# A change to a kernel

A Trainium2 kernel in raw Bass. Each change is traced through the code before it is run; then its result is given, and at the end why.

## The inputs

From the reference program:

~~~python
D_MODEL = 1024
BATCH = 1
SEQ = 256
DEPTH = 1
DEC_BATCH = 1
DEC_SEQ = 512
PAST_LEN = 128
DIFF_HEADS = 4
DIFF_HEAD_DIM = 64
DIFF_WIDTH = DIFF_HEADS * 2 * DIFF_HEAD_DIM
NA_HEADS = 8
NA_HEAD_DIM = 64
NA_WIDTH = NA_HEADS * NA_HEAD_DIM
GRID_W = 64
NA_WIN_ROWS = 8
NA_WIN_COLS = 16
NA_QCB = NA_WIN_COLS
NA_KCB = 2 * NA_WIN_COLS
NA_NCB = GRID_W // NA_QCB
GATE_WIDTH = 2 * D_MODEL
IN_SPLITS = [DIFF_WIDTH, 2 * DIFF_WIDTH, 3 * DIFF_WIDTH, 3 * DIFF_WIDTH + NA_WIDTH, 3 * DIFF_WIDTH + 2 * NA_WIDTH, 3 * DIFF_WIDTH + 3 * NA_WIDTH]
IN_WIDTH = 3 * DIFF_WIDTH + 3 * NA_WIDTH + GATE_WIDTH
T5_BUCKETS = 32
T5_MAX_DIST = 128
Q_BLOCK = 128
N_EXPERTS = 16
EXPERT_FF = 2816
CAPACITY_FACTOR = 2
EPS = 1e-6
kernel_name = "hybrid_diffattn_natten_ec_encoder"
_drawn_inputs = setup_inputs
def setup_inputs(seed: int = 0) -> dict:
    key = jax.random.key(seed)
    ks = jax.random.split(key, 24)
    f32 = jnp.float32
    def nrm(k, shape, scale):
        return scale * jax.random.normal(k, shape, f32)
    def gain(k, shape):
        return 1.0 + 0.02 * jax.random.normal(k, shape, f32)
    return {
        "x_prompt": nrm(ks[0], (BATCH, SEQ, D_MODEL), 1.0),
        "x_sample": nrm(ks[1], (DEC_BATCH, DEC_SEQ, D_MODEL), 1.0),
        "norm1_g": gain(ks[2], (DEPTH, D_MODEL)),
        "w_in": nrm(ks[3], (DEPTH, D_MODEL, IN_WIDTH), D_MODEL ** -0.5),
        "diff_q_norm": gain(ks[4], (DEPTH, DIFF_HEAD_DIM)),
        "diff_k_norm": gain(ks[5], (DEPTH, DIFF_HEAD_DIM)),
        "lambda_q1": nrm(ks[6], (DEPTH, DIFF_HEAD_DIM), 0.1),
        "lambda_k1": nrm(ks[7], (DEPTH, DIFF_HEAD_DIM), 0.1),
        "lambda_q2": nrm(ks[8], (DEPTH, DIFF_HEAD_DIM), 0.1),
        "lambda_k2": nrm(ks[9], (DEPTH, DIFF_HEAD_DIM), 0.1),
        "diff_subln_g": gain(ks[10], (DEPTH, 2 * DIFF_HEAD_DIM)),
        "rel_bias": nrm(ks[11], (T5_BUCKETS, DIFF_HEADS), 0.2),
        "na_q_norm": gain(ks[12], (DEPTH, NA_HEAD_DIM)),
        "na_k_norm": gain(ks[13], (DEPTH, NA_HEAD_DIM)),
        "na_rpb": nrm(ks[14], (DEPTH, NA_HEADS, 2 * NA_WIN_ROWS - 1, 2 * NA_WIN_COLS - 1), 0.2),
        "w_branch_diff": nrm(ks[15], (DEPTH, DIFF_WIDTH, D_MODEL), DIFF_WIDTH ** -0.5),
        "w_branch_na": nrm(ks[16], (DEPTH, NA_WIDTH, D_MODEL), NA_WIDTH ** -0.5),
        "w_out": nrm(ks[17], (DEPTH, D_MODEL, D_MODEL), D_MODEL ** -0.5),
        "norm2_g": gain(ks[18], (DEPTH, D_MODEL)),
        "w_router": nrm(ks[19], (DEPTH, D_MODEL, N_EXPERTS), D_MODEL ** -0.5),
        "w_expert_gate": nrm(ks[20], (DEPTH, N_EXPERTS, D_MODEL, EXPERT_FF), D_MODEL ** -0.5),
        "w_expert_up": nrm(ks[21], (DEPTH, N_EXPERTS, D_MODEL, EXPERT_FF), D_MODEL ** -0.5),
        "w_expert_down": nrm(ks[22], (DEPTH, N_EXPERTS, EXPERT_FF, D_MODEL), EXPERT_FF ** -0.5),
    }
def setup_inputs(seed=0):
    import zlib
    import numpy as np
    out = dict(_drawn_inputs(seed))
    spreads = {}
    factors = {'norm1_g': 2.838,
     'diff_q_norm': 4.521,
     'diff_k_norm': 3.909,
     'lambda_q1': 3.732,
     'lambda_k2': 8.0,
     'diff_subln_g': 4.205,
     'na_q_norm': 8.0,
     'na_k_norm': 8.0,
     'na_rpb': 2.69,
     'norm2_g': 3.677}
    for name, (base, spread) in spreads.items():
        noise = np.random.default_rng([zlib.crc32(name.encode()), seed]).standard_normal(out[name].shape)
        drawn = base * np.exp(spread * noise) if base else spread * noise
        out[name] = __import__('jax').numpy.asarray(drawn.astype(out[name].dtype))
    for name, factor in factors.items():
        out[name] = (out[name] * factor).astype(out[name].dtype)
    return out
~~~

## The kernel

This version passes the check below. Parts that the changes do not touch are left out, as marked.

~~~python
import math
from contextlib import ExitStack
import concourse.bass as bass
from concourse import mybir
P = 128
D = 1024
SP_, SS = 256, 512
N = SP_ + SS
NT = N // P
KD = D // P
HW = 512
FF = 2816
E = 16
HF = FF // 2
QF = FF // 4
QC = QF // 2
FT = HF // P
CP, CS = 2 * SP_ // E, 2 * SS // E
CAP = CP + CS
EPS = 1e-6
LAM0 = 0.8 - 0.6 * math.exp(0.0)
BW = 896
NA_ROWS = 15
GROUPS = [(0, 2), (2, 4)]
# ... lines 25 to 28 left out
ALU = mybir.AluOpType
ACT = mybir.ActivationFunctionType
AX = mybir.AxisListType
C_ID, C_MASK, C_TOK, C_SLOT, C_POW = 0, 128, 192, 198, 262
C_W = C_POW + 64
UNIT = 4 * 512
CHUNKS = []
for _stage, _kinds in (("pd", ("q", "k", "v")), ("pn", ("q", "k", "v")),
                       ("g", ("gate_d0", "br_d0", "gate_d1", "br_d1", "gate_n0", "br_n0", "gate_n1", "br_n1")),
                       ("o", ("out0", "out1"))):
    for _kind in _kinds:
        _at = CHUNKS[-1][2] + CHUNKS[-1][3] if CHUNKS else 0
        CHUNKS.append((_stage, _kind, _at, 1 if _kind[:2] == "br" else 2))
UNITS = CHUNKS[-1][2] + CHUNKS[-1][3]
START_EARLY = 5
XU = []
for _q in range(4):
    XU += [("gate", _q, 0), ("gate", _q, 1)]
    if _q == 2:
        XU += [("down", 0, _c) for _c in range(4)]
    XU += [("up", _q, 0), ("up", _q, 1)]
XU += [("down", 1, _c) for _c in range(4)]
NXU = len(XU)
XUNIT = 3 * D
DT = [(0, 2), (2, 3), (5, 3), (8, 3)]
HR = [(0, 5), (5, 3), (8, 3)]
RAWS, SPLITS = 4, 3
def after(kind, part, c=1):
    return XU.index((kind, part, c))
MISC = {after("gate", 1): [("hidden", 0)], after("gate", 2, 0): [("hidden", 1)], after("gate", 2): [("hidden", 2)],
        after("gate", 3, 0): [("hidden", 3)], after("up", 3): [("tokens", 0)],
        after("down", 1, 0): [("hidden", 4)], after("down", 1, 1): [("hidden", 5), ("tokens", 1)]}
for _j, _w in enumerate([_w for _w in range(2, NXU) if _w not in MISC][:12]):
    MISC[_w] = [("scatter", _j)]
USES = [(w, m) for w in sorted(MISC) for m in MISC[w]]
NU = len(USES)
PRE = 2
NH_ = sum(m[0] != "scatter" for _, m in USES)
def use_no(kind, i):
    return [m for _, m in USES].index((kind, i))
def encoder(nc, x_prompt, x_sample, norm1_g, w_in, diff_q_norm, diff_k_norm, lambda_q1, lambda_k1, lambda_q2,
            lambda_k2, diff_subln_g, rel_bias, na_q_norm, na_k_norm, na_rpb, w_branch_diff, w_branch_na, w_out,
            norm2_g, w_router, w_expert_gate, w_expert_up, w_expert_down, consts, t5_onehot, y_prompt, y_sample):
    ctx = ExitStack()
    with ctx:
        BASE = -(-nc.sbuf_base // 64) * 64
        def at(name, off, cols, parts=P, dt=F32):
            return nc.alloc_sbuf_tensor_at(name, [parts, cols], dt, offset=BASE + 4 * off)[:, :]
        def sem(name):
            return ctx.enter_context(nc.semaphore(name))
# ... lines 79 to 89 left out
        hTh = at("hT_high", 7104, 6144, dt=F32R).rearrange("p (k n) -> p k n", k=KD)
        hTl = at("hT_low", 13248, 6144, dt=F32R).rearrange("p (k n) -> p k n", k=KD)
# ... lines 92 to 95 left out
        kT = [at(f"kT{r}", off, 3072).rearrange("p (c n) -> p c n", c=4) for r, off in enumerate((34752, 49280))]
# ... lines 97 to 105 left out
        t5b = at("t5b", 44992, 1024, 4)
        t5t = at("t5t", 47808, 4, 32)
        napad = at("napad", 47872, 128, 120)
        t5h = at("t5h", 48000, 1024, 32)
        lamv = at("lamv", 49024, 256).rearrange("p (v d) -> p v d", v=4)
# ... lines 111 to 119 left out
        G = at("G", 27072, 4 * E * 64, dt=BF16).rearrange("p (b e s) -> p b e s", b=4, e=E)
        rk = at("rk", 29120, 96).rearrange("p (t e) -> p t e", t=NT)
        R = at("R", 29216, 192).rearrange("p (t e c) -> p t e c", t=NT, c=2)
# ... lines 123 to 155 left out
        gains = small[:, 120:128]
# ... lines 157 to 161 left out
        PS = ctx.enter_context(nc.psum_tensor("PS", [P, 8, 512], F32))
        t5_dram = nc.dram_tensor("t5_dram", [4, 1024], F32, kind="Internal").ap()
        na_dram = nc.dram_tensor("na_dram", [120, 128], F32, kind="Internal").ap()
        t5_rep = nc.dram_tensor("t5_rep", [4, P, 1024], F32, kind="Internal").ap()
        na_rep = nc.dram_tensor("na_rep", [8, 64, NA_ROWS * 128], F32, kind="Internal").ap()
        t_dram = nc.dram_tensor("t_dram", [N, D], F32, kind="Internal").ap()
        s_x = [sem(f"x_loaded{t}") for t in range(NT)]
        s_cst = sem("constants_loaded")
        s_lamv = sem("lambdas_loaded")
        s_tab = sem("tables_loaded")
        s_nz = sem("na_pad_zeroed")
        s_kz = sem("keys_zeroed")
        s_nt = sem("na_table_in_pad")
        s_tm = sem("t5_rows_ready")
        s_tc = sem("t5_rows_in_sbuf")
# ... lines 177 to 187 left out
        w_split = sem("unit_split_ready")
        w_prod = sem("unit_tile_products")
        x_loaded = [sem(f"x_unit_loaded{b}") for b in range(RAWS)]
        x_high = sem("x_unit_high_ready")
# ... lines 192 to 194 left out
        def S(stage, name):
            k = f"{stage}_{name}"
            if k not in sems:
                sems[k] = sem(k)
            return sems[k]
        chain_count = [0]
        def xsrc(a, b, t):
            return a[t * P:(t + 1) * P, :] if t < 2 else b[(t - 2) * P:(t - 1) * P, :]
        def items(heads):
            return [(h, qt, t0, nt) for h in range(heads) for (t0, nt) in GROUPS for qt in range(nt)]
        ATT = {"diff": items(4), "na": items(8)}
        HPI = NT
        def stage_done(eng, k):
            eng.wait_ge(s_pha, k)
            eng.wait_ge(s_phd, k)
        def product_done(eng, chunk, t):
            eng.wait_ge(w_prod, NT * (chunk[2] + chunk[3] - 1) + t + 1)
        OUT = UNITS - 4
        def out_done(eng, t, c):
            eng.wait_ge(w_prod, NT * OUT + 4 * t + 2 * c + 2)
        def split_slot(n):
            return (wh_o[:, n - OUT - 2], wl_o[:, n - OUT - 2]) if n >= OUT + 2 else (wh[:, n % 2], wl[:, n % 2])
        def unit_width(w):
            return DT[XU[w][2]][1] * D if XU[w][0] == "down" else 4 * QF
        block = ctx.enter_context(nc.Block())
        @block.sync
        def _(sp):
            for t in range(NT):
                sp.dma_start(xv[:, t, :], xsrc(x_prompt, x_sample, t)).then_inc(s_x[t], 16)
            def src_of(stage, kind, u):
                if kind[:2] == "br":
                    src, c0 = {"d": w_branch_diff, "n": w_branch_na}[kind[3]], 512 * int(kind[4])
                elif stage == "o":
                    src, c0 = w_out, 512 * int(kind[3])
                elif stage == "g":
                    src, c0 = w_in, 6 * HW + {"d": 0, "n": D}[kind[5]] + 512 * int(kind[6])
                else:
                    src, c0 = w_in, HW * ({"pd": 0, "pn": 3}[stage] + "qkv".index(kind))
                return src[u * 512:(u + 1) * 512, c0:c0 + 512].rearrange("(k p) c -> p k c", p=P)
            for stage, kind, u0, nu in CHUNKS:
                for u in range(u0, u0 + nu):
                    if u >= 2:
                        sp.wait_ge(w_split, u - 1)
                    sp.dma_start(wraw[:, u % 2], src_of(stage, kind, u - u0)).then_inc(w_loaded[u % 2], 16)
                if kind == "out0":
                    sp.wait_ge(S("g", "yn_t"), NT)
                    for t in range(NT):
                        sp.dma_start(xv[:, t, :], xsrc(x_prompt, x_sample, t)).then_inc(s_x[t], 16)
            gate_src = w_expert_gate.rearrange("e (k p) f -> e p k f", p=P)
            up_src = w_expert_up.rearrange("e (k p) f -> e p k f", p=P)
            down_src = w_expert_down.rearrange("e (f p) d -> e p f d", p=P)
            stage_done(sp, 6)
            sp.wait_ge(S("o", "m_t"), 2 * NT)
            with sp.Fori(0, E) as e:
                for w, (kind, q, c) in enumerate(XU):
                    sp.wait_ge(x_split, e * NXU + w + 1)
                    b = w % RAWS
                    if kind == "down":
                        f0, nf = DT[c]
                        src = down_src[e, :, q * FT + f0:q * FT + f0 + nf, :]
                        dst = xraw[:, b, 0:nf * D].rearrange("p (f d) -> p f d", f=nf)
                    else:
                        src = (gate_src if kind == "gate" else up_src)[e, :, 4 * c:4 * c + 4, q * QF:(q + 1) * QF]
                        dst = xraw[:, b, 0:4 * QF].rearrange("p (k f) -> p k f", k=4)
                    sp.dma_start(dst, src).then_inc(x_loaded[b], 16)
            for t in range(NT):
                sp.wait_ge(S("x", "last_added"), 2 * t + 2)
                sp.dma_start(xsrc(y_prompt, y_sample, t), xv[:, t, :]).then_inc(S("x", "stored"), 16)
            sp.wait_ge(S("x", "stored"), 16 * NT)
        @block.gpsimd
        def _(pool):
# ... lines 266 to 269 left out
            def rsqrt(out, in_, w, wait, val, done):
                pool.wait_ge(wait, val)
                nc.gpsimd.tensor_tensor(out, in_, mhalf[:, 0:w], ALU.pow).then_inc(done, 1)
# ... lines 273 to 275 left out
            pool.dma_start(na_dram, napad).then_inc(s_scr, 16)
            pool.wait_ge(s_tc, 1)
            pool.dma_start(t5_dram, t5b).then_inc(s_scr, 16)
            pool.wait_ge(s_scr, 32)
            t5_src = bass.AP(t5_dram.tensor, 0, [[1024, 4], [0, P], [1, 1024]])
# ... lines 281 to 301 left out
            def mask_bias(nh):
                b = nh % 2
                pool.wait_ge(s_b[b], 32 * (nh // 2 - 2) + 64)
                v = bias[:, b, :].rearrange("p (j k) -> p j k", j=14)
                nc.gpsimd.tensor_tensor(v, v, mask.unsqueeze(1).to_broadcast((P, 14, 64)), ALU.add).then_inc(s_bm, 1)
            def norm_rs(stage, jobs, w):
                for j in range(jobs):
                    rsqrt(rs[:, j % 4, 0:w], ss[:, j % 4, 0:w], w, S(stage, "ss"), j + 1, S(stage, "rs"))
# ... lines 310 to 323 left out
            pool.wait_ge(S("o", "m_t"), 2 * NT)
            pool.dma_start(g2b, norm2_g.to_broadcast((P, D))).then_inc(S("rt", "g2"), 16)
            for t in range(NT):
                rsqrt(nrs[:, t:t + 1], nss[:, t:t + 1], 1, S("n2", "ss"), t + 1, S("n2", "rs"))
                pool.wait_ge(S("n2", "hn"), t + 1)
                pool.dma_start(t_dram[t * P:(t + 1) * P, :], tn[:, t % 2, :]).then_inc(S("n2", f"stored{t % 2}"), 16)
            nc.gpsimd.iota(iota_tok, pattern=[[1, N]], base=0, channel_multiplier=0,
                           allow_small_or_imprecise_dtypes=True).then_inc(S("x", "iota"), 1)
            pool.wait_ge(S("n2", "stored0"), 48)
            pool.wait_ge(S("n2", "stored1"), 48)
            pool.wait_ge(S("rt", "tables"), 1)
            for e in range(E + 1):
                if e == 1:
                    pool.wait_ge(S("x", "misc"), PRE)
                elif e > 1:
                    pool.wait_ge(S("x", "misc"), PRE + NU * (e - 2) + use_no("tokens", 1) + 1)
                col = min(e, E - 1) + 1
                pool.indirect_dma_start(xe, None, t_dram, bass.IndirectOffsetOnAxis(ap=idxi[:, col:col + 1], axis=0)
                                        ).then_inc(S("x", "xe"), 16)
            pool.wait_ge(S("x", "xe"), 16 * (E + 1))
        @block.tensor
        def _(pe):
            mm = nc.tensor.matmul
            pe.sem_inc(x_used, SPLITS)
            pe.wait_ge(s_cst, 32)
            pe.wait_ge(s_tab, 32)
            for b in range(2):
                i = mm(PS[0:4, 6 + b, :], t5t, t5h[:, b * 512:(b + 1) * 512], start=True, stop=True)
            i.then_inc(s_tm, 1)
            def split_product(out, sh, sl, mh, ml, first, last):
                mm(out, sh, mh, start=first, stop=False)
                mm(out, sh, ml, start=False, stop=False)
                return mm(out, sl, mh, start=False, stop=last)
            for t in range(NT):
                pe.wait_ge(S("n1", "hn"), t + 1)
                for q in range(2):
                    j = 2 * t + q
                    if j >= 4:
                        pe.wait_ge(S("n1", "tev"), j - 3)
                    for k in range(4):
                        i = nc.tensor.transpose(PS[:, j % 4, k * P:(k + 1) * P],
                                                hn[:, t % 2, (4 * q + k) * P:(4 * q + k + 1) * P], ident)
                    i.then_inc(S("n1", "tr"), 1)
            def transposes(stage, jt, src, done):
                if jt >= 2:
                    pe.wait_ge(S(stage, "tev"), jt - 1)
                for c in range(4):
                    i = nc.tensor.transpose(PS[:, 6 + jt % 2, c * P:(c + 1) * P], src[:, c * P:(c + 1) * P], ident)
                i.then_inc(S(stage, done), 1)
            def chunk_steps(chunks):
                return [(c, u, t) for c in range(len(chunks)) for u in range(chunks[c][3]) for t in range(NT)]
            def chunk_product(chunks, c, u, t, sh, sl, bank_free):
                stage, kind, u0, nu = chunks[c]
                n = u0 + u
                if t == 0:
                    pe.wait_ge(w_split, n + 1)
                if u == 0:
                    bank_free(c, t)
                for k in range(4):
                    i = split_product(PS[:, t, :], sh[:, 4 * u + k, t * P:(t + 1) * P],
                                      sl[:, 4 * u + k, t * P:(t + 1) * P], wh[:, n % 2, k], wl[:, n % 2, k],
                                      u == 0 and k == 0, u == nu - 1 and k == 3)
                i.then_inc(w_prod, 1)
            def after_attention(br, t):
                pe.wait_ge(S(br, "biased" if t < 4 else "aT"), len(ATT[br]))
            def project(stage, before):
                chunks = [c for c in CHUNKS if c[0] == stage]
                steps = chunk_steps(chunks)
                if before is None:
                    stage_done(pe, 1)
                def bank_free(c, t):
                    if c > 0:
                        pe.wait_ge(S(stage, "pused"), NT * (c - 1) + t + 1)
                    elif before is not None:
                        after_attention(before, t)
                done_at, jt = [], 0
                for n, (c, u, t) in enumerate(steps):
                    if before is None or n >= START_EARLY:
                        chunk_product(chunks, c, u, t, hTh, hTl, bank_free)
                    if u == 1 and c < 2:
                        done_at.append(n)
                    while jt < len(done_at) and n >= done_at[jt] + 2:
                        if jt == 0 and before is not None:
                            pe.wait_ge(S(before, "out"), len(ATT[before]))
                        pe.wait_ge(S(stage, "qn"), jt + 1)
                        transposes(stage, jt, qn[:, jt % 2, :], "tr")
                        jt += 1
            def attend(br, stage, following):
                pe.wait_ge(S(stage, "tev"), 2 * NT)
                pe.wait_ge(S(stage, "pused"), 2 * NT + 4)
                chunks = [c for c in CHUNKS if c[0] == following]
                L = ATT[br]
# ... lines 416 to 453 left out
            project("pd", None)
            pe.wait_ge(s_kz, 2)
            attend("diff", "pd", "pn")
            project("pn", "diff")
            attend("na", "pn", "g")
            chunks = [c for c in CHUNKS if c[0] == "g"]
            def g_bank_free(c, t):
                if c > 0:
                    kind = chunks[c - 1][1]
                    pe.wait_ge(S("g", "sig" if kind[:4] == "gate" else "mul"), NT * ((c - 1) // 2) + t + 1)
                else:
                    after_attention("na", t)
            def transpose_merged(j):
                t, q = j % NT, j // NT
                if j == 0:
                    pe.wait_ge(S("g", "tev"), 2 * NT)
                    pe.wait_ge(S("g", "mul"), 3 * NT)
                elif j >= NT:
                    pe.wait_ge(S("g", "mul"), 3 * NT + t + 1)
                if j >= 2:
                    pe.wait_ge(S("o", "tev"), j - 1)
                for k in range(4):
                    i = nc.tensor.transpose(PS[:, 6 + j % 2, k * P:(k + 1) * P],
                                            mm_[:, t, (4 * q + k) * P:(4 * q + k + 1) * P], ident)
                i.then_inc(S("o", "m_t"), 1)
            for n, (c, u, t) in enumerate(chunk_steps(chunks)):
# ... lines 480 to 489 left out
                if kind[:2] == "br" and u == 0 and t == 0:
                    pe.wait_ge(S("g", "tev"), NT if kind[3] == "d" else 2 * NT)
                sh, sl = (yTh, yTl) if kind[:2] == "br" else (hTh, hTl)
                if n >= START_EARLY:
# ... lines 494 to 497 left out
            pe.wait_ge(S("g", "mul"), 3 * NT + 4)
            def out_product(t, c):
                if t >= 2:
                    pe.wait_ge(S("o", "added"), 2 * (t - 2) + c + 1)
                for u in range(2):
                    n = OUT + 2 * c + u
                    if t == 0:
                        pe.wait_ge(w_split, n + 1)
                    if c == 0:
                        pe.wait_ge(S("o", "tev"), u * NT + t + 1)
                    uh, ul = split_slot(n)
                    for k in range(4):
                        i = split_product(PS[:, 2 * (t % 2) + c, :], hTh[:, 4 * u + k, t * P:(t + 1) * P],
                                          hTl[:, 4 * u + k, t * P:(t + 1) * P], uh[:, k], ul[:, k],
                                          u == 0 and k == 0, u == 1 and k == 3)
                    i.then_inc(w_prod, 1)
            def transpose_normed(t):
                pe.wait_ge(S("n2", "hn"), t + 1)
                for q in range(2):
                    j = 2 * t + q
                    if j >= 2:
                        pe.wait_ge(S("n2", "tev"), j - 1)
                    for k in range(4):
                        i = nc.tensor.transpose(PS[:, 4 + q, k * P:(k + 1) * P],
                                                tn[:, t % 2, (4 * q + k) * P:(4 * q + k + 1) * P], ident)
                    i.then_inc(S("n2", "tr"), 1)
            def router_logits(t):
                pe.wait_ge(S("n2", "tev"), 2 * t + 2)
                for k in range(KD):
                    i = mm(PS[:, 6, t * E:(t + 1) * E], tT[:, t % 2, k, :], wrt_v[:, k, :],
                           start=k == 0, stop=k == KD - 1)
                i.then_inc(S("rt", "logits"), 1)
            pe.wait_ge(S("rt", "wrt"), 16)
            for t in range(NT + 2):
                if t < NT:
                    out_product(t, 0)
                if t >= 2:
                    router_logits(t - 2)
                if t < NT:
                    out_product(t, 1)
                if 1 <= t <= NT:
                    transpose_normed(t - 1)
            pe.wait_ge(S("rt", "aff"), 1)
            for t in range(NT):
                i = nc.tensor.transpose(PS[0:E, t // 4, (t % 4) * P:(t % 4 + 1) * P], aff[:, t, :], ident)
            i.then_inc(S("rt", "affT"), 1)
            pe.wait_ge(S("rt", "rank"), 1)
            for t in range(NT):
                i = nc.tensor.transpose(PS[:, 7, t * E:(t + 1) * E], cumT[:, t * P:(t + 1) * P], ident[0:E, 0:E])
            i.then_inc(S("rt", "rkT"), 1)
            for t in range(NT):
                if t == 0:
# ... lines 550 to 555 left out
                for e in range(E):
                    i = mm(PS[p0:p0 + w, 3 if smp else 2, 6 * e:6 * e + 6], G[:, t % 4, e, 0:w],
                           R3[:, t, e].rearrange("p m c -> p (m c)"),
                           start=(t == first and e == 0), stop=t == last, skip_group_check=True)
                i.then_inc(S("rt", "slots"), 1)
            def transpose_tokens(q):
                for k in range(4):
                    i = nc.tensor.transpose(PS[:, 6 + q % 2, k * CAP:(k + 1) * CAP],
                                            xe[:, (4 * q + k) * P:(4 * q + k + 1) * P], ident[0:CAP, 0:CAP])
                i.then_inc(S("x", "misc"), 1)
            def scatter(j, bank):
                t, half = divmod(j, 2)
                lhs = scat[:, t * P:(t + 1) * P]
                cols = slice(half * 512, (half + 1) * 512)
                mm(PS[:, bank, :], lhs, yeh[:, cols], start=True, stop=False)
                mm(PS[:, bank, :], lhs, yel[:, cols], start=False, stop=True).then_inc(S("x", "misc"), 1)
            stage_done(pe, 7)
            pe.wait_ge(S("x", "xe"), 16)
# ... lines 574 to 633 left out
        def _(act):
            a_ = nc.scalar.activation
            unit = [0]
            def split_units(upto):
                while unit[0] < min(upto, UNITS):
                    n = unit[0]
                    act.wait_ge(w_loaded[n % 2], 16 * (n // 2 + 1))
                    if n >= OUT + 2:
                        act.wait_ge(s_phd, 6)
                    elif n >= 2:
                        act.wait_ge(w_prod, NT * (n - 1))
                    a_(split_slot(n)[0], wraw[:, n % 2], ACT.Copy).then_inc(w_high, 1)
                    unit[0] += 1
            for dst, src, done in ((cst, consts, s_cst), (g1b, norm1_g.to_broadcast((P, D)), s_cst),
                                   (t5h, t5_onehot, s_tab), (t5t, rel_bias, s_tab)):
                act.dma_start(dst, src).then_inc(done, 16)
            for i, lv in enumerate((lambda_q1, lambda_k1, lambda_q2, lambda_k2)):
                act.dma_start(lamv[:, i, :], lv.to_broadcast((P, 64))).then_inc(s_lamv, 16)
            for col, g, w in ((0, diff_q_norm, 64), (1, diff_k_norm, 64), (2, diff_subln_g, 128), (3, na_q_norm, 64),
                              (4, na_k_norm, 64)):
                for r in range(P // w):
                    act.dma_start(gains[r * w:(r + 1) * w, col:col + 1],
                                  g.rearrange("a d -> d a")).then_inc(s_lamv, 16)
            for t in range(NT):
                act.wait_ge(s_x[t], 16)
                if t > 0:
                    act.wait_ge(S("n1", "sq"), t)
                a_(junk, xv[:, t, :], ACT.Square, accum_out=nss[:, t:t + 1]).then_inc(S("n1", "sq"), 1)
            act.wait_ge(s_tm, 1)
            a_(t5b, PS[0:4, 6:8, :].rearrange("p b n -> p (b n)"), ACT.Copy).then_inc(s_tc, 1)
            for t in range(NT):
                for q in range(2):
                    j = 2 * t + q
                    act.wait_ge(S("n1", "tr"), j + 1)
                    a_(hTh[:, 4 * q:4 * q + 4, t * P:(t + 1) * P],
                       PS[:, j % 4, :].rearrange("p (k n) -> p k n", k=4), ACT.Copy).then_inc(S("n1", "high"), 1)
            split_units(2)
            act.wait_ge(S("n1", "high"), 2 * NT)
            act.sem_inc(s_pha, 1)
            act.wait_ge(s_lam, 1)
            a_(lam[:, 2:4], lam[:, 0:2], ACT.Exp).then_inc(s_lae, 1)
            def square(stage, j, src):
                if j >= 2:
                    act.wait_ge(S(stage, "ss"), j - 1)
                a_(sq[:, j % 2, :], src, ACT.Square).then_inc(S(stage, "sq"), 1)
            def evac_t(stage, jt, g0):
                c, t = divmod(jt, NT)
                act.wait_ge(S(stage, "tr"), jt + 1)
                src = PS[:, 6 + jt % 2, :].rearrange("p (c n) -> p c n", c=4)
                gain = gains[:, g0 + c:g0 + c + 1]
                if c == 0:
                    i = a_(qT[:, :, t * P:(t + 1) * P], src, ACT.Copy, scale=gain)
                else:
                    for r in range(2):
                        rows = slice(64 * r, 64 * r + 64)
                        i = a_(kT[r][rows, :, t * P:(t + 1) * P], src[rows], ACT.Copy, scale=gain[rows])
                i.then_inc(S(stage, "tev"), 1)
            def project(stage, g0):
                chunks = [c for c in CHUNKS if c[0] == stage]
                jt = 0
                for c, (_, kind, u0, nu) in enumerate(chunks):
                    split_units(u0 + nu + 1)
                    for t in range(NT):
                        j = NT * c + t
                        if c < 2:
                            product_done(act, chunks[c], t)
                            square(stage, j, PS[:, t, :])
                        if jt <= j - 2 and jt < 2 * NT:
                            evac_t(stage, jt, g0)
                            jt += 1
                    while c == 1 and jt < 2 * NT:
                        evac_t(stage, jt, g0)
                        jt += 1
                    split_units(u0 + nu + 2)
                act.wait_ge(S(stage, "tev"), 2 * NT)
                act.sem_inc(s_pha, 1)
            def attend(br):
                L = ATT[br]
                nm = 2 if br == "diff" else 1
                for step in range(len(L) + 3):
# ... lines 714 to 723 left out
                    if br == "diff" and 0 <= a < len(L):
                        n = L[a][3] * P
                        act.wait_ge(S(br, "ratio"), a + 1)
                        v = sT[:, a % 4, 1, 0:n]
                        a_(v, v, ACT.Copy, scale=ri[:, a % 8, 1:2]).then_inc(S(br, "second"), 1)
                    a = step - 3
                    if a >= 0:
                        n = L[a][3] * P
                        act.wait_ge(S(br, "tr"), a + 1)
                        if a >= 2:
                            act.wait_ge(S(br, "pv"), a - 1)
                        a_(aT[:, a % 2, 0:n], PS[:, 4 + a % 2, 0:n], ACT.Copy).then_inc(S(br, "aT"), 1)
                act.wait_ge(S(br, "aT"), len(L))
                act.sem_inc(s_pha, 1)
# ... lines 738 to 744 left out
            attend("na")
            def high_t(stage, jt, dst, signal, val, gain=None):
                act.wait_ge(signal, val)
                src = PS[:, 6 + jt % 2, :].rearrange("p (c n) -> p c n", c=4)
                i = a_(dst, src, ACT.Copy) if gain is None else a_(dst, src, ACT.Copy, scale=gain)
                i.then_inc(S(stage, "high"), 1)
            def merged_high(j):
                t, q = j % NT, j // NT
                high_t("o", j, hTh[:, 4 * q:4 * q + 4, t * P:(t + 1) * P], S("o", "m_t"), j + 1)
            chunks = [c for c in CHUNKS if c[0] == "g"]
            for c, (_, kind, u0, nu) in enumerate(chunks):
                split_units(u0 + nu + 1)
                if kind[:4] == "gate":
                    half = int(kind[6])
                    for t in range(NT):
# ... lines 760 to 769 left out
                        dst = mm_[:, t, half * 512:(half + 1) * 512] if kind[5] == "d" else sg_n[:, t, :]
                        a_(dst, PS[:, t, :], ACT.Sigmoid).then_inc(S("g", "sig"), 1)
                if kind == "br_n1":
                    for j in range(NT, NT + 4):
# ... lines 774 to 781 left out
            for t in range(NT + 1):
                if t < NT:
                    act.wait_ge(S("o", "added"), 2 * t + 2)
                    if t >= 2:
                        act.wait_ge(S("n2", "tr"), 2 * (t - 1))
                        act.wait_ge(S("n2", f"stored{t % 2}"), 16 * (t // 2))
                    a_(tn[:, t % 2, :], xv[:, t, :], ACT.Square, accum_out=nss[:, t:t + 1]).then_inc(S("n2", "sq"), 1)
                if t > 0:
                    for q in range(2):
# ... lines 791 to 794 left out
                        a_(tT[:, (t - 1) % 2, 4 * q:4 * q + 4, :], PS[:, 4 + q, :].rearrange("p (k n) -> p k n", k=4),
                           ACT.Copy).then_inc(S("n2", "tev"), 1)
            def unit_high(e, w):
                act.wait_ge(x_loaded[w % RAWS], e * 16 * (NXU // RAWS) + 16 * (w // RAWS + 1))
                act.wait_ge(x_used, e * NXU + w + 1)
                n = unit_width(w)
                a_(xh[:, w % SPLITS, 0:n], xraw[:, w % RAWS, 0:n], ACT.Copy).then_inc(x_high, 1)
            unit_high(0, 0)
            act.wait_ge(S("rt", "shift"), 1)
# ... lines 804 to 812 left out
            def misc_high(what, j, n, bank):
                act.wait_ge(S("x", "misc"), n)
                c0, w = (j * 4 * CAP, 4 * CAP) if what == "tokens" else (HR[j % 3][0] * CAP, HR[j % 3][1] * CAP)
                dst = xTh if what == "tokens" else hidh
                a_(dst[:, c0:c0 + w], PS[:, bank, 0:w], ACT.Copy).then_inc(S("x", "misc_high"), 1)
            for q in range(PRE):
                misc_high("tokens", q, q + 1, 6 + q)
# ... lines 820 to 843 left out
            with act.Fori(0, E - 1) as e:
                expert_body(e, False)
            expert_body(E - 1, True)
            act.wait_ge(S("x", "cur"), E + 1)
            act.wait_ge(x_used, NXU * E + SPLITS)
            for half in range(2):
                i = a_(yeh[:, half * 512:(half + 1) * 512], PS[0:CAP, 4 + half, :], ACT.Copy, scale=cur_g)
            i.then_inc(S("x", "ye_high"), 1)
        @block.vector
        def _(dve):
            v = nc.vector
            def link(ins):
                chain_count[0] += 1
                ins.then_inc(s_dv, 1)
                dve.wait_ge(s_dv, chain_count[0])
            unit = [0]
            def low(out, src, high):
                return v.tensor_tensor(out, src, high.bitcast(F32), ALU.subtract)
            def split_units(upto):
                while unit[0] < min(upto, UNITS):
                    n = unit[0]
                    dve.wait_ge(w_high, n + 1)
                    high, lows = split_slot(n)
                    low(lows, wraw[:, n % 2], high).then_inc(w_split, 1)
                    unit[0] += 1
            dve.sem_inc(x_split, RAWS - 1)
            for r in range(2):
                v.memset(kT[r][64 * (1 - r):64 * (2 - r)], 0.0).then_inc(s_kz, 1)
            dve.wait_ge(s_cst, 32)
            def mean_eps(out, in_, w, done):
                return v.tensor_scalar(out, in_, 1.0 / w, EPS, ALU.mult, ALU.add).then_inc(done, 1)
            def norm_tokens(stage, gb, dst, bufs_free, then):
                for t in range(NT + 2):
                    if t < NT:
                        dve.wait_ge(S(stage, "sq"), t + 1)
                        mean_eps(nss[:, t:t + 1], nss[:, t:t + 1], D, S(stage, "ss"))
                    if 0 < t <= NT:
                        u = t - 1
                        dve.wait_ge(S(stage, "rs"), u + 1)
                        bufs_free(u)
                        v.scalar_tensor_tensor(dst[:, u % 2, :], xv[:, u, :], nrs[:, u:u + 1], gb, ALU.mult,
                                               ALU.mult).then_inc(S(stage, "hn"), 1)
                    if t > 1:
                        then(t - 2)
            def hn_free(u):
                if u >= 2:
                    dve.wait_ge(S("n1", "tr"), 2 * (u - 1))
            def hT_low(t):
                for q in range(2):
                    j = 2 * t + q
                    dve.wait_ge(S("n1", "high"), j + 1)
                    dst = (slice(None), slice(4 * q, 4 * q + 4), slice(t * P, (t + 1) * P))
                    low(hTl[dst], PS[:, j % 4, :].rearrange("p (k n) -> p k n", k=4), hTh[dst]
                        ).then_inc(S("n1", "tev"), 1)
            norm_tokens("n1", g1b, hn, hn_free, hT_low)
            split_units(2)
            dve.wait_ge(S("n1", "tev"), 2 * NT)
            dve.sem_inc(s_phd, 1)
            dve.wait_ge(s_lamv, 16 * 13)
            for m in range(2):
                i = v.tensor_tensor(lamv[:, 2 * m, :], lamv[:, 2 * m, :], lamv[:, 2 * m + 1, :], ALU.mult)
            link(i)
            for m in range(2):
                i = v.tensor_reduce(lam[:, m:m + 1], lamv[:, 2 * m, :], AX.X, ALU.add)
            i.then_inc(s_lam, 1)
            dve.wait_ge(s_lam, 1)
            for c, s_ in ((0, 0.125), (2, 1.0 - LAM0), (3, 0.125)):
                i = v.tensor_scalar(gains[:, c:c + 1], gains[:, c:c + 1], s_, None, ALU.mult)
            dve.wait_ge(s_lae, 1)
            link(v.scalar_tensor_tensor(lam[:, 0:1], lam[:, 2:3], LAM0, lam[:, 3:4], ALU.add, ALU.subtract))
            def reduce_sq(stage, j, heads, hd):
                dve.wait_ge(S(stage, "sq"), j + 1)
                if j >= 4:
                    dve.wait_ge(S(stage, "qn"), j - 3)
                link(v.tensor_reduce(ss[:, j % 4, 0:heads], sq[:, j % 2, :].rearrange("p (h d) -> p h d", h=heads),
                                     AX.X, ALU.add))
                mean_eps(ss[:, j % 4, 0:heads], ss[:, j % 4, 0:heads], hd, S(stage, "ss"))
            def scale_q(stage, j, dst, src, heads, hd):
                dve.wait_ge(S(stage, "rs"), j + 1)
                r = rs[:, j % 4, 0:heads].unsqueeze(2).to_broadcast((P, heads, hd))
                return v.tensor_tensor(dst.rearrange("p (h d) -> p h d", h=heads),
                                       src.rearrange("p (h d) -> p h d", h=heads), r, ALU.mult
                                       ).then_inc(S(stage, "qn"), 1)
            def scale_proj(stage, j):
                if j >= 2:
                    dve.wait_ge(S(stage, "tr"), j - 1)
                scale_q(stage, j, qn[:, j % 2, :], PS[:, j % NT, :], 8, 64)
                dve.wait_ge(S(stage, "qn"), j + 1)
                dve.sem_inc(S(stage, "pused"), 1)
            def project(stage):
                chunks = [c for c in CHUNKS if c[0] == stage]
                for c, (_, kind, u0, nu) in enumerate(chunks):
                    split_units(u0 + nu + 1)
                    for t in range(NT):
                        j = NT * c + t
                        if c < 2:
                            reduce_sq(stage, j, 8, 64)
                            if t > 0:
                                scale_proj(stage, j - 1)
                        else:
                            product_done(dve, chunks[c], t)
                            v.tensor_copy(vv[:, t, :], PS[:, t, :]).then_inc(S(stage, "pused"), 1)
                    if c < 2:
                        scale_proj(stage, NT * c + NT - 1)
                    split_units(u0 + nu + 2)
                dve.wait_ge(S(stage, "pused"), 3 * NT)
                dve.sem_inc(s_phd, 1)
            def attend(br):
                L = ATT[br]
# ... lines 953 to 1014 left out
            attend("na")
            def low_t(stage, jt, dl, dh, gain=None):
                dve.wait_ge(S(stage, "high"), jt + 1)
                src = PS[:, 6 + jt % 2, :].rearrange("p (c n) -> p c n", c=4)
                if gain is None:
                    i = low(dl, src, dh)
                else:
                    dl2, dh2 = dl, dh.bitcast(F32)
                    i = v.scalar_tensor_tensor(dl2, src, gain, dh2, ALU.mult, ALU.subtract)
                i.then_inc(S(stage, "tev"), 1)
            def merged_low(j):
                t, q = j % NT, j // NT
                dst = (slice(None), slice(4 * q, 4 * q + 4), slice(t * P, (t + 1) * P))
                low_t("o", j, hTl[dst], hTh[dst])
# ... lines 1029 to 1074 left out
            def unit_low(e, w):
                n = unit_width(w)
                dve.wait_ge(x_high, e * NXU + w + 1)
                low(xl[:, w % SPLITS, 0:n], xraw[:, w % RAWS, 0:n], xh[:, w % SPLITS, 0:n]).then_inc(x_split, 1)
            dve.wait_ge(S("rt", "logits"), NT)
            lg = PS[:, 6, 0:NT * E].rearrange("p (t e) -> p t e", t=NT)
            v.tensor_copy(aff, lg)
            v.tensor_reduce(rmx, lg, AX.X, ALU.max, negate=True).then_inc(S("rt", "shift"), 1)
            unit_low(0, 0)
            dve.wait_ge(S("rt", "exp"), 1)
            link(v.reciprocal(rrs, rsm))
            v.tensor_tensor(aff, aff, rrs.unsqueeze(2).to_broadcast((P, NT, E)), ALU.mult).then_inc(S("rt", "aff"), 1)
            dve.wait_ge(S("rt", "aff"), 1)
            v.tensor_copy(R[:, :, :, 1], aff)
# ... lines 1089 to 1135 left out
            def misc_low(what, j, n, n_high, bank):
                dve.wait_ge(S("x", "misc_high"), n_high)
                c0, w = (j * 4 * CAP, 4 * CAP) if what == "tokens" else (HR[j % 3][0] * CAP, HR[j % 3][1] * CAP)
                dh, dl = (xTh, xTl) if what == "tokens" else (hidh, hidl)
                low(dl[:, c0:c0 + w], PS[:, bank, 0:w], dh[:, c0:c0 + w]).then_inc(S("x", "misc_read"), 1)
            def slot_tables(e, val):
                v.tensor_copy(cur_f, idxf[:, bass.ds(e, 1)])
                v.tensor_copy(cur_g, gate_s[:, bass.ds(e, 1)]).then_inc(S("x", "cur"), 1)
                dve.wait_ge(S("x", "cur"), val)
                v.tensor_scalar(scat, iota_tok, cur_f, None, ALU.is_equal).then_inc(S("x", "onehot"), 1)
            def result_low(val):
                dve.wait_ge(S("x", "ye_high"), val)
                for half in range(2):
                    cols = slice(half * 512, (half + 1) * 512)
                    i = v.scalar_tensor_tensor(yel[:, cols], PS[0:CAP, 4 + half, :], cur_g,
                                               yeh[:, cols].bitcast(F32), ALU.mult, ALU.subtract)
                i.then_inc(S("x", "ye_low"), 1)
# ... lines 1153 to 1197 left out
_INS = ["x_prompt", "x_sample", "norm1_g", "w_in", "diff_q_norm", "diff_k_norm", "lambda_q1", "lambda_k1",
# ... lines 1199 to 1206 left out
    col = np.arange(P) % 64
# ... lines 1208 to 1220 left out
def kernel(**inputs):
# ... lines 1222 to 1226 left out
    def give(name, a):
        arrays[name] = a
        args.append(nc.dram_tensor(name, a.shape, mybir.dt.from_np(a.dtype), kind="ExternalInput").ap())
# ... lines 1230 to 1235 left out
    args.append(nc.dram_tensor("out_prompt", (SP_, D), F32, kind="ExternalOutput").ap())
    args.append(nc.dram_tensor("out_sample", (SS, D), F32, kind="ExternalOutput").ap())
# ... lines 1238 to 1242 left out
~~~

## The check

Each version is built for the chip and then run in the instruction-level simulator with its race detector on. The run must end, and the outputs must be finite and agree with the reference within bounds. A version can fail by a data race, a semaphore race, a deadlock, NaN or inf, wrong values, a read of memory that it has not written, or a refusal by the build. The simulator fills memory that was never written with NaN and refuses most reads of bytes that still belong to an earlier tile.

## Change 1, to the kernel above

~~~diff
--- before.py
+++ after.py
@@ -40,6 +40,7 @@
         _at = CHUNKS[-1][2] + CHUNKS[-1][3] if CHUNKS else 0
         CHUNKS.append((_stage, _kind, _at, 1 if _kind[:2] == "br" else 2))
 UNITS = CHUNKS[-1][2] + CHUNKS[-1][3]
+OUT_ORDER = [(0, 0), (1, 0), (0, 1), (1, 1)] + [(_t, _c) for _t in range(2, NT) for _c in range(2)]
 START_EARLY = 5
 XU = []
 for _q in range(4):
@@ -211,7 +212,7 @@
             eng.wait_ge(w_prod, NT * (chunk[2] + chunk[3] - 1) + t + 1)
         OUT = UNITS - 4
         def out_done(eng, t, c):
-            eng.wait_ge(w_prod, NT * OUT + 4 * t + 2 * c + 2)
+            eng.wait_ge(w_prod, NT * OUT + 2 * OUT_ORDER.index((t, c)) + 2)
         def split_slot(n):
             return (wh_o[:, n - OUT - 2], wl_o[:, n - OUT - 2]) if n >= OUT + 2 else (wh[:, n % 2], wl[:, n % 2])
         def unit_width(w):
@@ -236,6 +237,14 @@
                     if u >= 2:
                         sp.wait_ge(w_split, u - 1)
                     sp.dma_start(wraw[:, u % 2], src_of(stage, kind, u - u0)).then_inc(w_loaded[u % 2], 16)
+                if u0 == 0:
+                    for i, lv in enumerate((lambda_q1, lambda_k1, lambda_q2, lambda_k2)):
+                        sp.dma_start(lamv[:, i, :], lv.to_broadcast((P, 64))).then_inc(s_lamv, 16)
+                    for col, g, w in ((0, diff_q_norm, 64), (1, diff_k_norm, 64), (2, diff_subln_g, 128),
+                                      (3, na_q_norm, 64), (4, na_k_norm, 64)):
+                        for r in range(P // w):
+                            sp.dma_start(gains[r * w:(r + 1) * w, col:col + 1],
+                                         g.rearrange("a d -> d a")).then_inc(s_lamv, 16)
                 if kind == "out0":
                     sp.wait_ge(S("g", "yn_t"), NT)
                     for t in range(NT):
@@ -348,7 +357,7 @@
             pe.wait_ge(s_cst, 32)
             pe.wait_ge(s_tab, 32)
             for b in range(2):
-                i = mm(PS[0:4, 6 + b, :], t5t, t5h[:, b * 512:(b + 1) * 512], start=True, stop=True)
+                i = mm(PS[0:4, 2 + b, :], t5t, t5h[:, b * 512:(b + 1) * 512], start=True, stop=True)
             i.then_inc(s_tm, 1)
             def split_product(out, sh, sl, mh, ml, first, last):
                 mm(out, sh, mh, start=first, stop=False)
@@ -361,7 +370,7 @@
                     if j >= 4:
                         pe.wait_ge(S("n1", "tev"), j - 3)
                     for k in range(4):
-                        i = nc.tensor.transpose(PS[:, j % 4, k * P:(k + 1) * P],
+                        i = nc.tensor.transpose(PS[:, 4 + j % 4, k * P:(k + 1) * P],
                                                 hn[:, t % 2, (4 * q + k) * P:(4 * q + k + 1) * P], ident)
                     i.then_inc(S("n1", "tr"), 1)
             def transposes(stage, jt, src, done):
@@ -389,13 +398,15 @@
             def project(stage, before):
                 chunks = [c for c in CHUNKS if c[0] == stage]
                 steps = chunk_steps(chunks)
-                if before is None:
-                    stage_done(pe, 1)
                 def bank_free(c, t):
                     if c > 0:
                         pe.wait_ge(S(stage, "pused"), NT * (c - 1) + t + 1)
                     elif before is not None:
                         after_attention(before, t)
+                    else:
+                        if t == 2:
+                            pe.wait_ge(s_tc, 1)
+                        pe.wait_ge(S("n1", "tev"), 2 * (t + 1) if t < 4 else 2 * NT)
                 done_at, jt = [], 0
                 for n, (c, u, t) in enumerate(steps):
                     if before is None or n >= START_EARLY:
@@ -529,12 +540,12 @@
                 i.then_inc(S("rt", "logits"), 1)
             pe.wait_ge(S("rt", "wrt"), 16)
             for t in range(NT + 2):
-                if t < NT:
-                    out_product(t, 0)
-                if t >= 2:
+                for i, (tile, c) in enumerate(OUT_ORDER[2 * t:2 * t + 2]):
+                    if i == 1 and t >= 2:
+                        router_logits(t - 2)
+                    out_product(tile, c)
+                if t >= NT:
                     router_logits(t - 2)
-                if t < NT:
-                    out_product(t, 1)
                 if 1 <= t <= NT:
                     transpose_normed(t - 1)
             pe.wait_ge(S("rt", "aff"), 1)
@@ -647,27 +658,21 @@
             for dst, src, done in ((cst, consts, s_cst), (g1b, norm1_g.to_broadcast((P, D)), s_cst),
                                    (t5h, t5_onehot, s_tab), (t5t, rel_bias, s_tab)):
                 act.dma_start(dst, src).then_inc(done, 16)
-            for i, lv in enumerate((lambda_q1, lambda_k1, lambda_q2, lambda_k2)):
-                act.dma_start(lamv[:, i, :], lv.to_broadcast((P, 64))).then_inc(s_lamv, 16)
-            for col, g, w in ((0, diff_q_norm, 64), (1, diff_k_norm, 64), (2, diff_subln_g, 128), (3, na_q_norm, 64),
-                              (4, na_k_norm, 64)):
-                for r in range(P // w):
-                    act.dma_start(gains[r * w:(r + 1) * w, col:col + 1],
-                                  g.rearrange("a d -> d a")).then_inc(s_lamv, 16)
             for t in range(NT):
                 act.wait_ge(s_x[t], 16)
                 if t > 0:
                     act.wait_ge(S("n1", "sq"), t)
                 a_(junk, xv[:, t, :], ACT.Square, accum_out=nss[:, t:t + 1]).then_inc(S("n1", "sq"), 1)
             act.wait_ge(s_tm, 1)
-            a_(t5b, PS[0:4, 6:8, :].rearrange("p b n -> p (b n)"), ACT.Copy).then_inc(s_tc, 1)
+            a_(t5b, PS[0:4, 2:4, :].rearrange("p b n -> p (b n)"), ACT.Copy).then_inc(s_tc, 1)
             for t in range(NT):
                 for q in range(2):
                     j = 2 * t + q
                     act.wait_ge(S("n1", "tr"), j + 1)
                     a_(hTh[:, 4 * q:4 * q + 4, t * P:(t + 1) * P],
-                       PS[:, j % 4, :].rearrange("p (k n) -> p k n", k=4), ACT.Copy).then_inc(S("n1", "high"), 1)
-            split_units(2)
+                       PS[:, 4 + j % 4, :].rearrange("p (k n) -> p k n", k=4), ACT.Copy).then_inc(S("n1", "high"), 1)
+                if t % 2 == 1:
+                    split_units(t // 2 + 1)
             act.wait_ge(S("n1", "high"), 2 * NT)
             act.sem_inc(s_pha, 1)
             act.wait_ge(s_lam, 1)
@@ -867,8 +872,6 @@
                     low(lows, wraw[:, n % 2], high).then_inc(w_split, 1)
                     unit[0] += 1
             dve.sem_inc(x_split, RAWS - 1)
-            for r in range(2):
-                v.memset(kT[r][64 * (1 - r):64 * (2 - r)], 0.0).then_inc(s_kz, 1)
             dve.wait_ge(s_cst, 32)
             def mean_eps(out, in_, w, done):
                 return v.tensor_scalar(out, in_, 1.0 / w, EPS, ALU.mult, ALU.add).then_inc(done, 1)
@@ -893,10 +896,11 @@
                     j = 2 * t + q
                     dve.wait_ge(S("n1", "high"), j + 1)
                     dst = (slice(None), slice(4 * q, 4 * q + 4), slice(t * P, (t + 1) * P))
-                    low(hTl[dst], PS[:, j % 4, :].rearrange("p (k n) -> p k n", k=4), hTh[dst]
+                    low(hTl[dst], PS[:, 4 + j % 4, :].rearrange("p (k n) -> p k n", k=4), hTh[dst]
                         ).then_inc(S("n1", "tev"), 1)
+                if t % 2 == 1:
+                    split_units(t // 2 + 1)
             norm_tokens("n1", g1b, hn, hn_free, hT_low)
-            split_units(2)
             dve.wait_ge(S("n1", "tev"), 2 * NT)
             dve.sem_inc(s_phd, 1)
             dve.wait_ge(s_lamv, 16 * 13)
@@ -911,6 +915,8 @@
                 i = v.tensor_scalar(gains[:, c:c + 1], gains[:, c:c + 1], s_, None, ALU.mult)
             dve.wait_ge(s_lae, 1)
             link(v.scalar_tensor_tensor(lam[:, 0:1], lam[:, 2:3], LAM0, lam[:, 3:4], ALU.add, ALU.subtract))
+            for r in range(2):
+                v.memset(kT[r][64 * (1 - r):64 * (2 - r)], 0.0).then_inc(s_kz, 1)
             def reduce_sq(stage, j, heads, hd):
                 dve.wait_ge(S(stage, "sq"), j + 1)
                 if j >= 4:
~~~

### Trace

1. The hunks, in order.
- `OUT_ORDER`: new list, (0,0),(1,0),(0,1),(1,1), then (2,0)…(5,1).
- `out_done`: new `w_prod` target.
- SP issues the `lamv` and `gains` loads on `s_lamv` after the first chunk's units.
- T5 matmul: banks 6,7 become 2,3.
- n1 transposes: banks 0-3 become 4-7.
- PE `project`: `stage_done(pe, 1)` removed; new waits on `s_tc` and `n1_tev`.
- PE out loop follows `OUT_ORDER`; `router_logits` placed anew.
- ACT: loads removed, banks renamed, `split_units` inside the loop.
- DVE: `kT` memsets removed from the start; `hT_low` banks and `split_units`; memsets added after the lambda code.

2. Moved loads. 4 lambda loads plus 2+2+1+2+2 = 9 gain loads give 13, matching `dve.wait_ge(s_lamv, 16 * 13)`. `u0 == 0` holds for one chunk only. SP has no wait before them (u = 0, 1). The dtypes and patterns are unchanged and both queues are HWDGE, so the move is legal. ACT reads `gains` after `s_lam`, which follows that DVE wait.

3. Split units inside the loop. ACT: t=1 gives `split_units(1)` (unit 0), t=3 unit 1, t=5 `split_units(3)`, unit 2. The old code stopped at 2 units, so unit 2 now comes earlier. For n=2 ACT waits `w_loaded[0]` ≥ 32 and `w_prod` ≥ NT·(n−1) = 6. Can these be met before `act.sem_inc(s_pha, 1)`?
- `w_loaded[0]` ≥ 32: SP waits `w_split` ≥ 1, given by DVE in `hT_low(1)`, after `w_high` ≥ 1 from ACT t=1. ACT t=1 needs `n1_tr` ≥ 4, which needs `hn` ≥ 2, given by DVE before `hT_low(1)`. Met.
- `w_prod` ≥ 6: the products (0,0,0..5). They need `w_split` ≥ 1, `s_tc` and `n1_tev` ≥ 2, 4, 6, 8, 12, 12. `tev` 12 comes from the two `low` calls of `hT_low(5)`, which need `high` ≥ 12. ACT issues that copy before `split_units(3)`, and DVE issues both lows before its own `split_units(3)`. PE no longer waits on `s_pha`/`s_phd` ahead of the first projection, so no cycle forms.

4. Continuing. Products (0,1,t) need `w_split` ≥ 2, from `hT_low(3)`. DVE's unit 2 waits `w_high` ≥ 3, then raises `s_phd`, handles the lambdas and raises `s_lam`. ACT runs Exp, then `project`: `split_units(3)` does nothing, `product_done` wants `w_prod` ≥ 7+t, which PE reaches unaided. Unit 2 overwrites `wh[:, 0]`, `wl[:, 0]` only after `w_prod` ≥ 6, when all six readers of unit 0 are complete; DVE's write follows through `w_high`.

5. Banks at the start. PE transposes for j=0..11 use banks 4,5,6,7,4,…; reuse at j ≥ 4 waits `tev` ≥ j−3, the last reader of j−4 (DVE reads after ACT's `high`). Products write bank t. Banks 0,1 have no earlier user. Banks 2,3 hold the T5 result, read by ACT until `s_tc`; `pe.wait_ge(s_tc, 1)` at t=2 precedes both. Banks 4,5 last held j=8,9; t=4,5 wait `tev` ≥ 12. Banks 6,7 (j=10,11) are next written by `transposes("pd")`, after that same wait in PE's stream. While t=0..3 write banks 0-3, ACT and DVE touch only 4-7, so no bank is shared.

6. `hTh`/`hTl` reads. Product (0,u,t) reads token columns t·128…, written by j=2t, 2t+1. `tev` ≥ 2t+2 covers both the lows and, through `high`, the highs. For u=1 all twelve are covered.

7. Moved `kT` memsets, the addresses. `kT[0]` spans words 34752–37824 and is written on partitions 64–127. `kT[1]` spans 49280–52352, partitions 0–63. `lamv` ends at 49024+256 = 49280, `t5h` at 49024; no printed buffer overlaps. The declarations of `qT`, `junk`, `g1b`, `hn`, `bias` are left out. Could the later memset destroy data? `junk`, `g1b` and `hn` are finished by `tev` ≥ 12, earlier in DVE's stream. ACT writes `kT[r][rows]` on the opposite partition half. PE's reads follow `pe.wait_ge(s_kz, 2)`. Whether Pool waits on `s_kz` in its left-out lines cannot be seen.

8. The memsets' neighbours on DVE. The `gains` scaling has no increment of its own; it is followed by the linked `scalar_tensor_tensor`, whose `s_dv` wait stands before the memsets. ACT reads `gains` in `evac_t` after `pd_tr`, which follows `qn`, later in DVE's stream. That chain is untouched.

9. Out products, counts. OUT·6 increments precede; each `out_product` adds 2, so position i ends at 6·OUT+2i+2, equal to the new `out_done`. For (1,0): +4 (old +6); (0,1): +6 (old +4); (2,0): index 4, +10; (5,1): index 11, +24. Banks: (0,0)→0, (1,0)→2, (0,1)→1, (1,1)→3.

10. Waits inside `out_product`. `w_split` is waited only for t == 0: (0,0) precedes (1,0), (0,1) precedes (1,1), so every unit is covered. (1,0) waits `o_tev` ≥ 2 and 8, covering (1,1). Is bank 2 free when (1,0) now comes second? `pe.wait_ge(S("g", "mul"), 3 * NT + 4)` precedes the whole loop and by its count covers tiles 0–3 of `br_n1`. Units OUT+2, OUT+3 use `wh_o`, gated by `s_phd` ≥ 6 and not by `w_prod`, so (1,0) overwrites nothing and blocks nothing.

11. Deadlock in the out loop? Trip 0: (0,0),(1,0). Trip 1: (0,1),(1,1), `transpose_normed(0)`, which needs `n2_hn` ≥ 1, from `added` ≥ 2. DVE's adds are left out. `added` is counted as 2t+c+1 by ACT and PE, which fits t-major order: add (0,0) at +2, (0,1) at +6, both reached before PE's wait. If DVE adds in `OUT_ORDER` instead the diff would show it; it does not. Trip 2: (2,0) waits `added` ≥ 1 for bank 0, `router_logits(0)`, (2,1) waits ≥ 2. Trip 3: (3,0) waits ≥ 3, (3,1) ≥ 4. Trips 6,7: empty slices, `router_logits(4)`, `(5)`. Logits run for 0..5 once each, in the old positions.

12. Does (1,0) need `o_tev` ≥ 8 before a unit split that (0,1) used to release? PE's `transpose_merged` calls for j ≤ 9 stand before the loop by ACT's `range(NT, NT + 4)`; the placing of j=10,11 and DVE's order of `merged_low` against `split_units` are left out. (1,0) now blocks earlier than (0,1), but needs only PE work already issued.

13. Weighing. No printed line shows an unordered access, an unmet wait or a wrong count. The riskiest new access is the first projection writing banks 2–5 over the T5 result and n1 transposes, closed by `pe.wait_ge(s_tc, 1)` and `n1_tev` ≥ 12. The remaining risk lies in unseen overlaps of the `kT` memsets. The forecast is a pass.

Verdict before the run: it passes the check (chance of passing: 77 in 100).

### Result

The version passed the check.

## Why change 1 passed

A near version failed with a data race:

~~~text
PsumBankConflict: PSUM bank conflict (core 0): Activation READ(PS) and the earlier PE WRITE(PS) both use PSUM bank 6, partitions 0-31, and nothing orders them: the earlier instruction is PE instruction #14 and engine Activation is only synchronized with PE instructions through #2.
Prior Instruction I-625 :  PE Matmult out=[dt.float32@PS_set+3456:[[4096, 128], [1, 128]]] in=[dt.float32@cst_49_set:[[326, 128], [1, 128]], dt.float32@hn_74_set+1408:[[2048, 128], [1, 128]]] start_tensor_calc=True stop_tensor_calc=True is_transpose=True tile_size=(128, 128) tile_position=(0, 0)  update:S[n1_tr]++1
[cut]
~~~

From that version to this one:

~~~diff
--- before.py
+++ after.py
@@ -241,9 +241,9 @@
                     for i, lv in enumerate((lambda_q1, lambda_k1, lambda_q2, lambda_k2)):
                         sp.dma_start(lamv[:, i, :], lv.to_broadcast((P, 64))).then_inc(s_lamv, 16)
-                    for col, g, w in ((0, diff_q_norm, 64), (1, diff_k_norm, 64), (2, diff_subln_g, 128), (3, na_q_norm, 64),
-                                      (4, na_k_norm, 64)):
+                    for col, g, w in ((0, diff_q_norm, 64), (1, diff_k_norm, 64), (2, diff_subln_g, 128),
+                                      (3, na_q_norm, 64), (4, na_k_norm, 64)):
                         for r in range(P // w):
                             sp.dma_start(gains[r * w:(r + 1) * w, col:col + 1],
-                                          g.rearrange("a d -> d a")).then_inc(s_lamv, 16)
+                                         g.rearrange("a d -> d a")).then_inc(s_lamv, 16)
                 if kind == "out0":
                     sp.wait_ge(S("g", "yn_t"), NT)
@@ -358,5 +358,5 @@
             pe.wait_ge(s_tab, 32)
             for b in range(2):
-                i = mm(PS[0:4, 6 + b, :], t5t, t5h[:, b * 512:(b + 1) * 512], start=True, stop=True)
+                i = mm(PS[0:4, 2 + b, :], t5t, t5h[:, b * 512:(b + 1) * 512], start=True, stop=True)
             i.then_inc(s_tm, 1)
             def split_product(out, sh, sl, mh, ml, first, last):
@@ -405,4 +405,6 @@
                         after_attention(before, t)
                     else:
+                        if t == 2:
+                            pe.wait_ge(s_tc, 1)
                         pe.wait_ge(S("n1", "tev"), 2 * (t + 1) if t < 4 else 2 * NT)
                 done_at, jt = [], 0
@@ -663,5 +665,5 @@
                 a_(junk, xv[:, t, :], ACT.Square, accum_out=nss[:, t:t + 1]).then_inc(S("n1", "sq"), 1)
             act.wait_ge(s_tm, 1)
-            a_(t5b, PS[0:4, 6:8, :].rearrange("p b n -> p (b n)"), ACT.Copy).then_inc(s_tc, 1)
+            a_(t5b, PS[0:4, 2:4, :].rearrange("p b n -> p (b n)"), ACT.Copy).then_inc(s_tc, 1)
             for t in range(NT):
                 for q in range(2):
~~~

The tightest place is the start of the kernel, where three users share PSUM: the T5 matmul, the n1 transposes and the first projection. The change moves the transposes to `PS[:, 4 + j % 4, ...]`, so j=2 and j=3 write banks 6 and 7.

The near version left the T5 result there: `mm(PS[0:4, 6 + b, :], ...)`, read by ACT's copy `a_(t5b, PS[0:4, 6:8, :]...)`. That copy waits only on `s_tm`, and the j=2 transposes wait only on `n1_hn` ≥ 2. The message shows this gap: a transpose of `hn` into bank 6, PE instruction #14 (2 matmuls plus 12 transposes), while Activation is synchronized through #2, the last T5 matmul. The Activation read is the `t5b` copy: it is ACT's first PSUM read, and every later one follows a wait on `n1_tr`, which would synchronize ACT past #2. In the original kernel these lines were safe because the transposes used banks 0-3.

The rule comes from the message and from the Trainium skill, "PSUM — Partial Sum Buffer": two engines must not touch one bank and quadrant unordered; on the chip, when the two accesses happen at once, this raises a collision error and corrupts reads. Here the transpose could also overwrite the T5 rows.

The passing version moves T5 to banks 2 and 3. Their next writers are the products for t=2 and t=3, held by `pe.wait_ge(s_tc, 1)` at `t == 2`.

The trace in hindsight. Step 5 decided it: it listed the users of each bank, kept T5 (banks 2, 3) apart from the transposes (4-7), and named `pe.wait_ge(s_tc, 1)`. One clause of step 4 is false: PE does not reach `w_prod` ≥ 7+t unaided for every t. After the product (0,1,2), at `w_prod` = 9, it waits at `pe.wait_ge(S(stage, "qn"), jt + 1)`, so t ≥ 3 depends on ACT, Pool and DVE. No cycle forms, because the first `qn` needs only `w_prod` ≥ 8. Step 7 rested on left-out buffer declarations and Pool lines, step 11 on DVE's left-out adds, and step 12 on the unseen placing of `transpose_merged` and `merged_low`; step 10 read the `mul` count without its increments. The run settles these for the simulator: the later `kT` memsets destroyed nothing needed, and the out loop ended without deadlock.

To carry over. When a ring of PSUM banks is renumbered, list every other user of the new banks, one-off start-up matmuls included, and find for each the wait that puts its last read before the next PE write. A result moved out of the way needs the same wait against the next writer of its new bank.
